# A change to a kernel

A Trainium2 kernel in Tile. Each change is traced through the code before it is run; then its result is given, and at the end why.

## The inputs

From the reference program:

~~~python
D_MODEL = 2048
BATCH = 1
SEQ = 512
DEPTH = 1
CHUNK = 64
Q_BLOCK = 128
EPS = 1e-6
SB_HEADS = 8
SB_HEAD_DIM = 128
SB_WIDTH = SB_HEADS * SB_HEAD_DIM
MLA_HEADS = 8
MLA_NOPE_DIM = 128
MLA_ROPE_DIM = 64
MLA_QK_DIM = MLA_NOPE_DIM + MLA_ROPE_DIM
MLA_V_DIM = 128
MLA_WIDTH = MLA_HEADS * MLA_V_DIM
Q_LORA_RANK = 512
KV_LORA_RANK = 256
ROPE_THETA = 10000.0
D_MIX = SB_WIDTH + MLA_WIDTH
IN_SPLITS = (SB_WIDTH, SB_WIDTH, SB_WIDTH, SB_WIDTH,
             Q_LORA_RANK, KV_LORA_RANK, MLA_ROPE_DIM, MLA_WIDTH)
D_IN = sum(IN_SPLITS)
kernel_name = 'hybrid_stickbreak_mla_block'
_drawn_inputs = setup_inputs
def setup_inputs(seed: int = 0) -> dict:
    key = jax.random.key(seed)
    ks = jax.random.split(key, 12)
    f32 = jnp.float32
    x = jax.random.normal(ks[0], (BATCH, SEQ, D_MODEL), f32)
    positions = jnp.broadcast_to(jnp.arange(SEQ, dtype=jnp.int32)[None, :], (BATCH, SEQ))
    pre_norm_w = 1.0 + 0.05 * jax.random.normal(ks[1], (DEPTH, D_MODEL), f32)
    w_in = jax.random.normal(ks[2], (DEPTH, D_MODEL, D_IN), f32) * D_MODEL ** -0.5
    q_norm_w = 1.0 + 0.05 * jax.random.normal(ks[3], (DEPTH, Q_LORA_RANK), f32)
    w_q_up = jax.random.normal(ks[4], (DEPTH, Q_LORA_RANK, MLA_HEADS * MLA_QK_DIM), f32) * Q_LORA_RANK ** -0.5
    kv_norm_w = 1.0 + 0.05 * jax.random.normal(ks[5], (DEPTH, KV_LORA_RANK), f32)
    w_kv_up = jax.random.normal(ks[6], (DEPTH, KV_LORA_RANK, MLA_HEADS * (MLA_NOPE_DIM + MLA_V_DIM)), f32) * KV_LORA_RANK ** -0.5
    w_out = jax.random.normal(ks[7], (DEPTH, D_MIX, D_MODEL), f32) * D_MIX ** -0.5
    post_norm_w = 1.0 + 0.05 * jax.random.normal(ks[8], (DEPTH, D_MODEL), f32)
    return {'x': x, 'positions': positions, 'pre_norm_w': pre_norm_w, 'w_in': w_in,
            'q_norm_w': q_norm_w, 'w_q_up': w_q_up, 'kv_norm_w': kv_norm_w, 'w_kv_up': w_kv_up,
            'w_out': w_out, 'post_norm_w': post_norm_w}
def setup_inputs(seed=0):
    import zlib
    import numpy as np
    out = dict(_drawn_inputs(seed))
    spreads = {}
    factors = {'q_norm_w': 8.0, 'kv_norm_w': 5.421}
    for name, (base, spread) in spreads.items():
        noise = np.random.default_rng([zlib.crc32(name.encode()), seed]).standard_normal(out[name].shape)
        drawn = base * np.exp(spread * noise) if base else spread * noise
        out[name] = __import__('jax').numpy.asarray(drawn.astype(out[name].dtype))
    for name, factor in factors.items():
        out[name] = (out[name] * factor).astype(out[name].dtype)
    return out
~~~

## The kernel

This version passes the check below.

~~~python
import math
from contextlib import ExitStack
import numpy as np
import concourse.bass as bass
import concourse.tile as tile
from concourse import mybir
from concourse._compat import with_exitstack
F32 = mybir.dt.float32
F32R = mybir.dt.float32r
BF16 = mybir.dt.bfloat16
I32 = mybir.dt.int32
AF = mybir.ActivationFunctionType
ALU = mybir.AluOpType
AX = mybir.AxisListType
PSUM = bass.MemoryType.PSUM
P = 128
S = 512
D = 2048
NK = D // P
NB = S // P
H = 8
EPS = 1e-6
NEG = -1.0e30
SB_SCALE = 1.0 / math.sqrt(128.0)
MLA_SCALE = 1.0 / math.sqrt(192.0)
MAGIC = 12582912.0
TWO_PI = 2.0 * math.pi
SIN_MAX = 3.1415925
SLOTS = {"g": 46, "q4": 4, "row": 6, "tr": 4, "t": 4, "gt": 2, "mv": 4, "qrt": 8}
N_RAW = 2
N_WARM = 10
N_HI = 3
def _bits(v, n):
    m, e = math.frexp(v)
    return math.ldexp(float(round(math.ldexp(m, n))), e - n)
def _parts(v, widths):
    out = []
    for n in widths:
        c = _bits(v, n)
        out.append(c)
        v -= c
    out.append(v)
    return out
@with_exitstack
def block(ctx: ExitStack, tc: tile.TileContext, a: dict):
    nc = tc.nc
    act, dve, pool, pe = nc.scalar, nc.vector, nc.gpsimd, nc.tensor
    const = ctx.enter_context(tc.tile_pool(name="const", bufs=1))
    gen = ctx.enter_context(tc.tile_pool(name="gen", bufs=1))
    dram = ctx.enter_context(tc.tile_pool(name="dram", bufs=1, space=bass.MemoryType.DRAM))
    ring = ctx.enter_context(tc.tile_pool(name="ring", bufs=N_RAW))
    tiny = ctx.enter_context(tc.tile_pool(name="tiny", bufs=16))
    psum = ctx.enter_context(tc.tile_pool(name="psum", bufs=4, space=PSUM))
    def g(name, dt=F32, tag="g"):
        return gen.tile([P, S], dt, tag=tag, name=name, bufs=SLOTS[tag])
    def bank(name, dt=F32):
        return psum.tile([P, S], dt, tag="ps", name=name, bufs=4)
    def zbank(name, dt=F32):
        return psum.tile([P, S], dt, tag="z", name=name, bufs=2)
    def tbank(name, dt=F32):
        return psum.tile([P, S], dt, tag="t", name=name, bufs=2)
    def sm(name):
        return g(name, tag="row")[:, :P]
    def tn(name, n=1):
        return tiny.tile([P, n], F32, tag="tiny", name=name)
    def load(out, in_):
        tc.keep_in_program_order(nc.sync.dma_start(out=out, in_=in_))
    def tokens(t, b):
        return t[:, b * P:(b + 1) * P]
    def split(hi, lo, src, scale=None, pin=False):
        if scale is None:
            i = act.copy(out=hi, in_=src)
            if pin:
                tc.keep_in_program_order(i)
            dve.tensor_tensor(out=lo, in0=src, in1=hi.bitcast(F32), op=ALU.subtract)
        else:
            act.activation(out=hi, in_=src, func=AF.Copy, scale=scale)
            dve.scalar_tensor_tensor(out=lo, in0=src, scalar=scale, in1=hi.bitcast(F32), op0=ALU.mult, op1=ALU.subtract)
    def weights(src, n):
        raw = ring.tile([P, 1024], F32, tag="raw", name="raw", bufs=N_RAW)
        load(out=raw[:, :n], in_=src)
        hi = ring.tile([P, 1024], F32R, tag="whi", name="whi", bufs=N_HI)
        lo = ring.tile([P, 1024], F32R, tag="wlo", name="wlo", bufs=N_HI)
        split(hi[:, :n], lo[:, :n], raw[:, :n])
        return hi, lo
    def small_weights(src, n, pin=False):
        raw = ring.tile([P, 768], F32, tag="mraw", name="mraw", bufs=1)
        pool.dma_start(out=raw[:, :n], in_=src)
        hi = ring.tile([P, 768], F32R, tag="mhi", name="mhi", bufs=1)
        lo = ring.tile([P, 768], F32R, tag="mlo", name="mlo", bufs=1)
        split(hi[:, :n], lo[:, :n], raw[:, :n], pin=pin)
        return hi, lo
    def mm(out, lhsT, rhs, start, stop, **kw):
        tc.keep_in_program_order(pe.matmul(out=out, lhsT=lhsT, rhs=rhs, start=start, stop=stop, **kw))
    def transpose(out, in_, identity):
        tc.keep_in_program_order(pe.transpose(out, in_, identity))
    def mm3(out, sth, stl, mvh, mvl, first, last, **kw):
        mm(out, sth, mvh, first, False, **kw)
        mm(out, sth, mvl, False, False, **kw)
        mm(out, stl, mvh, False, last, **kw)
    pre_w = const.tile([P, NK], F32, name="pre_w")
    nc.scalar.dma_start(out=pre_w, in_=a["pre_w"])
    mhalf = const.tile([P, NB], F32, name="mhalf")
    pool.memset(mhalf, -0.5)
    zero = const.tile([P, 1], F32, name="zero")
    pool.memset(zero, 0.0)
    warm = tn("warm")
    act.activation(out=warm, in_=zero, func=AF.Square)
    ones = const.tile([P, P], F32, name="ones")
    pool.memset(ones, 1.0)
    ident = const.tile([P, P], F32, name="ident")
    pool.affine_select(out=ident, in_=ones, compare_op=ALU.is_equal, fill=0.0, base=0, pattern=[[-1, P]], channel_multiplier=1)
    ident_r = const.tile([P, P], F32R, name="ident_r")
    zeros = sm("zeros")
    pool.memset(zeros, 0.0)
    m_sb = const.tile([P, P], F32, name="m_sb")
    pool.affine_select(out=m_sb, in_=zeros, compare_op=ALU.is_gt, fill=NEG, base=0, pattern=[[-1, P]], channel_multiplier=1)
    rstd_bc = const.tile([P, S], F32, name="rstd_bc")
    def rms_factor(name, ss, n, cols):
        m = tn(name + "_m", cols)
        dve.tensor_scalar(out=m, in0=ss, scalar1=1.0 / n, scalar2=EPS, op0=ALU.mult, op1=ALU.add)
        r = const.tile([P, cols], F32, name=name)
        pool.tensor_tensor(out=r, in0=m, in1=mhalf[:, :cols], op=ALU.pow)
        return r
    idle = g("idle", BF16)
    dve.memset(idle, 0.0)
    wb = zbank("warm_ps")
    for _ in range(N_WARM):
        mm(wb, idle[:, :P], idle, True, True)
    hh, hl = [], []
    ssx = const.tile([P, NB, 4], F32, name="ssx")
    x_pieces = [(b, i) for b in range(NB) for i in range(4)]
    def load_h(k, cuts=(slice(0, S),)):
        xk = g(f"xt{k}")
        hi, lo = g(f"hh{k}", F32R), g(f"hl{k}", F32R)
        hh.append(hi)
        hl.append(lo)
        for c in cuts:
            load(out=xk[:, c], in_=a["xt"][k][:, c])
            split(hi[:, c], lo[:, c], xk[:, c], scale=pre_w[:, k:k + 1])
            yield
    def square_x(n):
        for b, i in x_pieces[:n]:
            xx = g(f"xs{b}_{i}")
            load(out=xx, in_=a["x"][b * P:(b + 1) * P, i * S:(i + 1) * S])
            act.activation(out=xx, in_=xx, func=AF.Square, accum_out=ssx[:, b, i:i + 1])
        del x_pieces[:n]
    def group_proj(src, width, banks, first=False):
        cuts = [(0, 1), (1, 2)] if first else [(0, 2)]
        cuts += [(k, k + 2) for k in range(2, NK, 2)]
        for k0, k1 in cuts:
            parts = []
            if first:
                parts = [load_h(k, (slice(0, 256), slice(256, S)) if k == 0 else (slice(0, S),)) for k in range(k0, k1)]
                for p_ in parts:
                    next(p_)
            i, o = k0 // 2, (k0 % 2) * width
            wh, wl = weights(src[i, :, o:o + (k1 - k0) * width], (k1 - k0) * width)
            for p_ in parts:
                next(p_, None)
            for k in range(k0, k1):
                c = slice((k - k0) * width, (k - k0 + 1) * width)
                if first and k == 0:
                    for st, mv in ((hh, wh), (hl, wh), (hh, wl)):
                        for b in range(NB):
                            mm(banks[b][:, :width], tokens(st[k], b), mv[:, c], st is hh and mv is wh, False)
                    continue
                for b in range(NB):
                    mm3(banks[b][:, :width], tokens(hh[k], b), tokens(hl[k], b), wh[:, c], wl[:, c], k == 0, k == NK - 1)
                    yield
            if first and k0 >= 4:
                square_x(3)
    def column_proj(t, out):
        for half in range(2):
            wh, wl = weights(a["w_t"][t, half], 1024)
            for j in range(8):
                k = half * 8 + j
                c = slice(j * P, (j + 1) * P)
                mm3(out, wh[:, c], wl[:, c], hh[k], hl[k], k == 0, k == NK - 1)
                yield
    cq_banks = [zbank("cq") for _ in range(2)] + [tbank("cq") for _ in range(2)]
    for _ in group_proj(a["w_cq"], 512, cq_banks, first=True):
        pass
    pos_i = tiny.tile([P, NB], I32, tag="tinyi", name="pos_i", bufs=1)
    pool.dma_start(out=pos_i, in_=a["pos"])
    pos = tn("pos", NB)
    tc.keep_in_program_order(dve.tensor_copy(out=pos, in_=pos_i))
    freq = sm("freq")[:, :32]
    pool.dma_start(out=freq, in_=a["freq"])
    ang = sm("ang")
    for b in range(NB):
        tc.keep_in_program_order(dve.tensor_scalar(out=ang[:, b * 32:(b + 1) * 32], in0=freq, scalar1=pos[:, b:b + 1], scalar2=None, op0=ALU.mult))
    def rounded(src, scale, name):
        t = sm(name)
        dve.tensor_scalar(out=t, in0=src, scalar1=scale, scalar2=MAGIC, op0=ALU.mult, op1=ALU.add)
        dve.tensor_scalar(out=t, in0=t, scalar1=-MAGIC, scalar2=None, op0=ALU.add)
        return t
    def fma(out, x, c, y):
        dve.scalar_tensor_tensor(out=out, in0=x, scalar=c, in1=y, op0=ALU.mult, op1=ALU.add)
    def turns(n, unit, name):
        c1, c2, c3 = _parts(math.fmod(unit / TWO_PI, 1.0), (12, 12))
        t = sm(name)
        dve.tensor_scalar(out=t, in0=n, scalar1=c1, scalar2=None, op0=ALU.mult)
        w = rounded(t, 1.0, name + "w")
        dve.tensor_tensor(out=t, in0=t, in1=w, op=ALU.subtract)
        fma(t, n, c2, t)
        fma(t, n, c3, t)
        return t
    def reduced(r, name):
        w = rounded(r, 1.0 / TWO_PI, name)
        for p_ in _parts(TWO_PI, (12, 12)):
            fma(r, w, -p_, r)
    big = rounded(ang, 2.0 ** -20, "big")
    fma(ang, big, -2.0 ** 20, ang)
    f1 = turns(big, 2.0 ** 20, "f1")
    mid = rounded(ang, 2.0 ** -8, "mid")
    fma(ang, mid, -2.0 ** 8, ang)
    f2 = turns(mid, 2.0 ** 8, "f2")
    dve.tensor_tensor(out=f1, in0=f1, in1=f2, op=ALU.add)
    reduced(ang, "w1")
    fma(ang, f1, TWO_PI, ang)
    reduced(ang, "w2")
    dve.tensor_scalar(out=ang, in0=ang, scalar1=SIN_MAX, scalar2=-SIN_MAX, op0=ALU.min, op1=ALU.max)
    sin = sm("sin")
    tc.keep_in_program_order(act.activation(out=sin, in_=ang, func=AF.Sin))
    neg = sm("neg")
    dve.tensor_scalar(out=neg, in0=ang, scalar1=-1.0, scalar2=None, op0=ALU.mult)
    dve.tensor_tensor(out=ang, in0=ang, in1=neg, op=ALU.max)
    dve.tensor_scalar(out=ang, in0=ang, scalar1=-1.0, scalar2=math.pi / 2, op0=ALU.mult, op1=ALU.add)
    cos = sm("cos")
    act.activation(out=cos, in_=ang, func=AF.Sin)
    tabs = {}
    for nm, s in (("k", 1.0), ("q", MLA_SCALE)):
        ct = const.tile([P, NB, 2, 32], F32, name="cos_" + nm)
        st = const.tile([P, NB, 2, 32], F32, name="sin_" + nm)
        cv, sv = cos.rearrange("p (b f) -> p b f", b=NB), sin.rearrange("p (b f) -> p b f", b=NB)
        for half in range(2):
            dve.tensor_scalar(out=ct[:, :, half, :], in0=cv, scalar1=s, scalar2=None, op0=ALU.mult)
            dve.tensor_scalar(out=st[:, :, half, :], in0=sv, scalar1=s if half else -s, scalar2=None, op0=ALU.mult)
        tabs[nm] = (ct, st)
    ss = const.tile([P, NB], F32, name="ss")
    dve.tensor_reduce(out=ss, in_=ssx, axis=AX.X, op=ALU.add)
    rstd = rms_factor("rstd", ss, D, NB)
    rq_pos = const.tile([P, NB], F32, name="rq_pos")
    dve.tensor_scalar(out=rq_pos, in0=rstd, scalar1=SB_SCALE, scalar2=None, op0=ALU.mult)
    rq_neg = const.tile([P, NB], F32, name="rq_neg")
    dve.tensor_scalar(out=rq_neg, in0=rstd, scalar1=-SB_SCALE, scalar2=None, op0=ALU.mult)
    dve.tensor_copy(out=ident_r, in_=ident)
    q_w = const.tile([P, 4], F32, name="q_w")
    pool.dma_start(out=q_w, in_=a["q_w"])
    kv_w = const.tile([P, 2], F32, name="kv_w")
    pool.dma_start(out=kv_w, in_=a["kv_w"])
    def latent(banks, n, width, name):
        ssl = const.tile([P, NB], F32, name=name + "ss")
        cs = []
        for b in range(NB):
            c = g(f"{name}{b}")
            dve.tensor_scalar(out=c[:, :width], in0=banks[b][:, :width], scalar1=rstd[:, b:b + 1], scalar2=None, op0=ALU.mult)
            junk = g("junk", tag="tr")
            act.activation(out=junk[:, :n], in_=c[:, :n], func=AF.Square, accum_out=ssl[:, b:b + 1])
            cs.append(c)
        return cs, ssl
    def latent_scale(cs, r, n):
        for b in range(NB):
            dve.tensor_scalar(out=cs[b][:, :n], in0=cs[b][:, :n], scalar1=r[:, b:b + 1], scalar2=None, op0=ALU.mult)
    def latent_t(cs, c, new_bank, w, name):
        tp = new_bank("tpc")
        for b in range(NB):
            transpose(tokens(tp, b), cs[b][:, c * P:(c + 1) * P], ident)
        hi, lo = g(f"{name}h{c}", F32R), g(f"{name}l{c}", F32R)
        split(hi, lo, tp, scale=w[:, c:c + 1])
        return hi, lo
    done = {}
    def gate(t, name):
        ps = bank("gps")
        yield from column_proj(t, ps)
        gr = g(name, tag="gt")
        dve.tensor_tensor(out=gr, in0=ps, in1=rstd_bc, op=ALU.mult)
        sg = g("sg", tag="tr")
        act.activation(out=sg, in_=gr, func=AF.Sigmoid)
        dve.tensor_tensor(out=gr, in0=gr, in1=sg, op=ALU.mult)
        return gr
    def sb_values(grp):
        banks = [bank(f"v{grp}_{b}") for b in range(NB)]
        yield from group_proj(a["w_v"][grp], S, banks)
        out = []
        for b in range(NB):
            hi, lo = g(f"vh{grp}_{b}", F32R), g(f"vl{grp}_{b}", F32R)
            split(hi, lo, banks[b], scale=rstd[:, b:b + 1])
            out.append((hi, lo))
        return out
    def sb_queries(h):
        ps = bank("qp")
        yield from column_proj(h * 3, ps)
        qh, ql = g("qh", F32R, "q4"), g("ql", F32R, "q4")
        split(qh, ql, ps)
        return qh, ql
    def sb_keys(h):
        ps = bank("kp")
        yield from column_proj(h * 3 + 1, ps)
        kr = g("kr", tag="tr")
        dve.tensor_tensor(out=kr, in0=ps, in1=rstd_bc, op=ALU.mult)
        kh, kl = g("kh", F32R, "q4"), g("kl", F32R, "q4")
        split(kh, kl, kr)
        return kh, kl
    order = list(range(H, 2 * H)) + list(range(H))
    msplit = []
    last_mixed = {}
    def split_mixed():
        n = len(msplit)
        if n == 2 * H:
            return
        i = order[n]
        tag = "qrt" if n < 4 else "g"
        hi, lo = g(f"mxh{i}", F32R, tag), g(f"mxl{i}", F32R, tag)
        if i == H - 1:
            mx = last_mixed[0]
        else:
            mx = g("mx", tag="mv")
            pool.dma_start(out=mx, in_=mixed[i])
        split(hi, lo, mx)
        msplit.append((hi, lo))
    def out_mm(ps, b, c, wh, wl):
        mh, ml = msplit[c]
        mm3(ps, tokens(mh, b), tokens(ml, b), wh, wl, c == 0, c == 15)
    ssy = [const.tile([P, 5], F32, name=f"ssy{b}") for b in range(NB)]
    ypw = [[] for _ in range(NB)]
    y_tags = iter(["q4"] * 4 + ["row"] * 6 + ["gt"] * 2 + ["tr"] * 5)
    def out_piece(b, ps, pw):
        n = len(ypw[b])
        w = ps.shape[1]
        junk = zbank("junk")
        act.activation(out=junk[:, :w], in_=ps, func=AF.Square, scale=1.0 / math.sqrt(D), accum_out=ssy[b][:, n:n + 1])
        y = g(f"y{b}", tag=next(y_tags))[:, :w]
        dve.tensor_tensor(out=y, in0=ps, in1=pw, op=ALU.mult)
        ypw[b].append(y)
    def post_weight(gi):
        pw = g("pw", tag="tr")
        load(out=pw, in_=a["post_w"][0:1, gi * S:(gi + 1) * S].broadcast_to([P, S]))
        return pw
    w_tags = iter(["t"] * 4 + ["mv"] * 4 + ["g"] * 22)
    ws = []
    def resident_weights():
        raw = ring.tile([P, 1024], F32, tag="raw", name="raw", bufs=N_RAW)
        load(out=raw, in_=a["w_o"][3, len(ws) // 2])
        for j in range(2):
            hi, lo = g("woh", F32R, next(w_tags)), g("wol", F32R, next(w_tags))
            split(hi, lo, raw[:, j * S:(j + 1) * S])
            ws.append((hi, lo))
    def out_group(gi):
        banks = [bank(f"y{b}") for b in range(NB)]
        for i in range(8):
            wh, wl = weights(a["w_o"][gi, i], 1024)
            if i == 0:
                for _ in range(4):
                    split_mixed()
            if gi == 2 and i >= 3:
                resident_weights()
            for j in range(2):
                s_ = slice(j * S, (j + 1) * S)
                split_mixed()
                for b in range(NB):
                    out_mm(banks[b], b, i * 2 + j, wh[:, s_], wl[:, s_])
                    yield
        pw = post_weight(gi)
        for b in range(NB):
            out_piece(b, banks[b], pw)
    def filler():
        yield from group_proj(a["w_ckv"], 320, kv_banks)
        done["ckv",] = True
        for h in range(H):
            done["mgate", h] = yield from gate(24 + h, "mg")
        for h in range(H):
            if h % 4 == 0:
                done["v", h // 4] = yield from sb_values(h // 4)
            done["q", h] = yield from sb_queries(h)
            done["k", h] = yield from sb_keys(h)
            done["gate", h] = yield from gate(h * 3 + 2, "gt")
        for gi in range(3):
            yield from out_group(gi)
    steps = filler()
    taken = [0]
    def fill(n):
        for _ in range(n):
            next(steps, None)
        taken[0] += n
    def need(*key):
        while key not in done:
            fill(1)
        return done[key]
    def rotary_queries(grp, new_bank):
        ct, st = tabs["q"]
        shape = [P, 4, 2, 32]
        raw = ring.tile([P, 1024], F32, tag="raw", name="raw", bufs=N_RAW)
        load(out=raw, in_=a["w_qr"][grp])
        ws = []
        for i in range(2):
            tag = ("q4", "t")[grp]
            hi, lo = g("wqh", F32R, tag), g("wql", F32R, tag)
            split(hi, lo, raw[:, i * S:(i + 1) * S])
            ws.append((hi, lo))
        ps = [new_bank("qrp") for _ in range(2)]
        for c in range(4):
            if c == 0:
                fill(5)
            wh, wl = ws[c // 2]
            s_ = slice((c % 2) * 256, (c % 2 + 1) * 256)
            for b in range(NB):
                o = ps[b // 2][:, (b % 2) * 256:(b % 2 + 1) * 256]
                mm3(o, tokens(cq[c][0], b), tokens(cq[c][1], b), wh[:, s_], wl[:, s_], c == 0 and b % 2 == 0, c == 3 and b % 2 == 1,
                    skip_group_check=True)
        stacks = []
        for b in range(NB):
            x = ps[b // 2][:, (b % 2) * 256:(b % 2 + 1) * 256].rearrange("p (h s f) -> p h s f", h=4, s=2)
            uw = g("qru", tag="tr")
            u4, w4 = (uw[:, i * 256:(i + 1) * 256].rearrange("p (h s f) -> p h s f", h=4, s=2) for i in range(2))
            dve.tensor_tensor(out=u4, in0=x, in1=ct[:, b].unsqueeze(1).broadcast_to(shape), op=ALU.mult)
            dve.tensor_tensor(out=w4, in0=x[:, :, ::-1, :], in1=st[:, b].unsqueeze(1).broadcast_to(shape), op=ALU.mult)
            dve.tensor_tensor(out=uw[:, :256], in0=uw[:, :256], in1=uw[:, 256:], op=ALU.add)
            u3 = uw[:, :256].rearrange("p (h f) -> p h f", h=4)
            q2 = g("qst", F32R, "row")
            q4 = q2.rearrange("p (h s f) -> p h s f", h=4, s=2)
            split(q4[:, :, 0, :], q4[:, :, 1, :], u3)
            stacks.append(q2)
        return stacks
    def rotary_turn(stacks):
        out = []
        for h in range(4):
            tp = zbank("qtp", F32R)
            for b in range(NB):
                transpose(tokens(tp, b), tokens(stacks[b], h), ident_r)
            t = g("qrt", F32R, "qrt")
            act.copy(out=t, in_=tp.bitcast(F32))
            out.append(t)
            fill(2)
        return out
    cqs, ssq = latent(cq_banks, 512, 512, "cq")
    latent_scale(cqs, rms_factor("rcq", ssq, 512, NB), 512)
    kv_banks = [bank("ckv") for _ in range(NB)]
    fill(20)
    cq = []
    for c in range(4):
        cq.append(latent_t(cqs, c, tbank, q_w, "cqt"))
        fill(2)
    stacks = [rotary_queries(0, zbank), rotary_queries(1, tbank)]
    fill(2)
    qrs = rotary_turn(stacks[0])
    fill(4)
    qrs += rotary_turn(stacks[1])
    rb_ps = zbank("rb_ps")
    for b in range(NB):
        dg = sm("dg")
        dve.tensor_scalar(out=dg, in0=ident, scalar1=rstd[:, b:b + 1], scalar2=None, op0=ALU.mult)
        mm(tokens(rb_ps, b), ones, dg, True, True)
    act.copy(out=rstd_bc, in_=rb_ps)
    while ("ckv",) not in done:
        fill(1)
    ckvs, sskv = latent(kv_banks, 256, 320, "ckv")
    ct, st = tabs["k"]
    kst = []
    for b in range(NB):
        x = ckvs[b][:, 256:320].rearrange("p (s f) -> p s f", s=2)
        uw = g("kru", tag="tr")
        u, w = (uw[:, i * 64:(i + 1) * 64].rearrange("p (s f) -> p s f", s=2) for i in range(2))
        dve.tensor_tensor(out=u, in0=x, in1=ct[:, b], op=ALU.mult)
        dve.tensor_tensor(out=w, in0=x[:, ::-1, :], in1=st[:, b], op=ALU.mult)
        dve.tensor_tensor(out=u, in0=u, in1=w, op=ALU.add)
        ks = g("krs", F32R, "row")
        for i in range(2):
            split(ks[:, i * 64:(i + 1) * 64], ks[:, P + i * 64:P + (i + 1) * 64], uw[:, :64])
        kst.append(ks)
    latent_scale(ckvs, rms_factor("rckv", sskv, 256, NB), 256)
    def row_tiles(name):
        t0, t1, t2 = (g(name, tag="row") for _ in range(3))
        return [t0[:, 384:], t1[:, :256], t0[:, :384], t2]
    class Weighted:
        def __init__(self, rows, vals, c0):
            self.rows, self.vals, self.c0, self.av, self.t = rows, vals, c0, None, {}
        def turn(self, j):
            tp = tbank("tp")
            for b in range(j, NB):
                transpose(tokens(tp, b), self.rows[b][:, j * P:(j + 1) * P], ident)
            th, tl = g("th", F32R, "t"), g("tl", F32R, "t")
            if j == NB - 1:
                pool.memset(tokens(th, 2).bitcast(F32), 0.0)
                pool.memset(tokens(tl, 2).bitcast(F32), 0.0)
            split(th[:, j * P:], tl[:, j * P:], tp[:, j * P:])
            self.t[j] = th, tl
        def add(self, j):
            if j == 0:
                self.av = tbank("av")
            lo_col = min(j, 2) * P
            (th, tl), (vh, vl) = self.t.pop(j), self.vals[j]
            c = slice(self.c0, self.c0 + P)
            mm3(self.av[:, lo_col:], vh[:, c], vl[:, c], th[:, lo_col:], tl[:, lo_col:], j == 0, j == NB - 1)
        def finish(self, gt):
            out = g("mix", tag="tr")
            dve.tensor_tensor(out=out, in0=self.av, in1=gt, op=ALU.mult)
            return out
    def put_aside(i, t):
        pool.dma_start(out=mixed[i], in_=t)
    def mla_values(pair):
        wh, wl = small_weights(a["w_kvv"][pair], 512)
        out = []
        for b in range(NB):
            ps = zbank("mv")
            for c in range(2):
                s_ = slice(c * 256, (c + 1) * 256)
                mm3(ps[:, :256], tokens(ckv[c][0], b), tokens(ckv[c][1], b), wh[:, s_], wl[:, s_], c == 0, c == 1)
            v = g("mv", F32R, "mv")
            split(v[:, :256], v[:, 256:], ps[:, :256])
            out.append((v[:, :256], v[:, 256:]))
            fill(1)
        return out
    class Latent:
        def __init__(self, h):
            self.w = small_weights(a["w_head"][h], 768, pin=h == 0)
            self.qr = qrs[h]
        def queries(self):
            wh, wl = self.w
            ps = zbank("mqp")
            for c in range(4):
                s_ = slice(c * P, (c + 1) * P)
                mm3(ps, wh[:, s_], wl[:, s_], cq[c][0], cq[c][1], c == 0, c == 3)
            self.q = g("mqh", F32R, "q4"), g("mql", F32R, "q4")
            split(*self.q, ps, scale=MLA_SCALE)
        def keys(self):
            wh, wl = self.w
            ps = zbank("mkp")
            for c in range(2):
                s_ = slice(512 + c * P, 512 + (c + 1) * P)
                mm3(ps, wh[:, s_], wl[:, s_], ckv[c][0], ckv[c][1], c == 0, c == 1)
            self.k = g("mkh", F32R, "q4"), g("mkl", F32R, "q4")
            split(*self.k, ps)
            self.rows = row_tiles("p")
        def scores(self, b):
            (qh, ql), (kh, kl) = self.q, self.k
            n = (b + 1) * P
            w = max(n, 256)
            z = zbank("mz")
            mm3(z[:, :w], tokens(qh, b), tokens(ql, b), kh[:, :w], kl[:, :w], True, False)
            mm(z[:, :w], tokens(self.qr, b), krh[:, :w], False, False)
            mm(z[:, :w], tokens(self.qr, b), krl[:, :w], False, True)
            dve.memset(z[:64, n - 64:n], NEG)
            nm, sm_, ri = tn("nm"), tn("sm"), tn("ri")
            dve.tensor_reduce(out=nm, in_=z[:, :n], axis=AX.X, op=ALU.max, negate=True)
            p_ = self.rows[b]
            act.activation(out=p_, in_=z[:, :n], func=AF.Exp, bias=nm, accum_out=sm_)
            dve.reciprocal(out=ri, in_=sm_)
            dve.tensor_scalar(out=p_, in0=p_, scalar1=ri, scalar2=None, op0=ALU.mult)
    mixed = [dram.tile([P, S], F32, name=f"mixed{i}") for i in range(2 * H)]
    heads = {0: Latent(0)}
    fill(8)
    ktp = [zbank("ktp", F32R) for _ in range(2)]
    krt = []
    for i in range(2):
        for b in range(NB):
            transpose(tokens(ktp[i], b), tokens(kst[b], i), ident_r)
        t = g("krt", F32R)
        act.copy(out=t, in_=ktp[i].bitcast(F32))
        krt.append(t)
    krh, krl = krt
    ckv = []
    for c in range(2):
        fill(1)
        ckv.append(latent_t(ckvs, c, tbank, kv_w, "ckvt"))
    vals = {}
    for h in range(H + 1):
        cur = nxt = None
        if h < H:
            nxt = heads[h] if h in heads else heads.setdefault(h, Latent(h))
            nxt.queries()
        if h:
            cur = Weighted(heads[h - 1].rows, vals[(h - 1) // 2], ((h - 1) % 2) * P)
            cur.turn(0)
        if nxt:
            nxt.keys()
        else:
            fill(2)
        fill(2)
        if cur:
            cur.add(0)
            cur.turn(1)
        fill(2)
        if h == 0:
            fill(2)
        if nxt:
            nxt.scores(0)
            nxt.scores(1)
        else:
            fill(1)
        if cur:
            cur.add(1)
            cur.turn(2)
        fill(3)
        if nxt:
            nxt.scores(2)
        if cur:
            cur.add(2)
            cur.turn(3)
        fill(2)
        if nxt:
            nxt.scores(3)
        fill(1)
        if cur:
            cur.add(3)
            put_aside(H + h - 1, cur.finish(need("mgate", h - 1)))
        if h < H and h % 2 == 0:
            fill(2)
            vals[h // 2] = mla_values(h // 2)
            fill(2)
        fill(max(0, 4 * NK + NK * (h + 2) - taken[0]))
    for h in range(H):
        kh, kl = need("k", h)
        qh, ql = need("q", h)
        fill(4)
        rows = row_tiles("beta")
        for b in range(NB):
            n = (b + 1) * P
            w = max(n, 256)
            z = zbank("z")
            mm3(z[:, :w], tokens(qh, b), tokens(ql, b), kh[:, :w], kl[:, :w], True, True)
            dve.tensor_tensor(out=z[:, n - P:n], in0=z[:, n - P:n], in1=m_sb, op=ALU.add)
            keep, prod, beta = g("keep", tag="tr"), g("prod", tag="tr"), rows[b]
            act.activation(out=keep[:, :n], in_=z[:, :n], func=AF.Sigmoid, scale=rq_neg[:, b:b + 1])
            act.activation(out=beta, in_=z[:, :n], func=AF.Sigmoid, scale=rq_pos[:, b:b + 1])
            dve.tensor_tensor_scan(out=prod[:, :n][:, ::-1], data0=keep[:, :n][:, ::-1], data1=zero.broadcast_to([P, n]),
                                   initial=1.0, op0=ALU.mult, op1=ALU.add)
            dve.tensor_tensor(out=beta[:, :n - 1], in0=beta[:, :n - 1], in1=prod[:, 1:n], op=ALU.mult)
            fill((1, 3, 3, 7)[b])
        cur = Weighted(rows, need("v", h // 4), (h % 4) * P)
        for j in range(NB):
            cur.turn(j)
            fill(3)
            cur.add(j)
        out = cur.finish(need("gate", h))
        if h == H - 1:
            last_mixed[0] = out
        else:
            put_aside(h, out)
    for _ in steps:
        pass
    pw = post_weight(3)
    for i in range(5, 8):
        wh, wl = weights(a["w_o"][3, i], 1024)
        ws += [(wh[:, :S], wl[:, :S]), (wh[:, S:], wl[:, S:])]
    for b in range(NB):
        xs = []
        for i in range(2):
            if b % 2:
                xr = [g("xr"), g("xr")]
            else:
                xr = ring.tile([P, 1024], F32, tag="raw", name="xr", bufs=N_RAW)
                xr = [xr[:, :S], xr[:, S:]]
            for j in range(2):
                load(out=xr[j], in_=a["x"][b * P:(b + 1) * P, (2 * i + j) * S:(2 * i + j + 1) * S])
            xs += xr
        cuts = [slice(0, S)] if b < NB - 1 else [slice(0, 256), slice(256, S)]
        part = tn("part")
        for n, s_ in enumerate(cuts):
            ps = bank(f"y{b}")[:, :s_.stop - s_.start]
            for c in range(16):
                out_mm(ps, b, c, ws[c][0][:, s_], ws[c][1][:, s_])
            if n == len(cuts) - 1:
                dve.tensor_reduce(out=part, in_=ssy[b][:, :3 + n], axis=AX.X, op=ALU.add)
                dve.tensor_scalar(out=part, in0=part, scalar1=EPS, scalar2=None, op0=ALU.add)
            out_piece(b, ps, pw[:, s_])
        r2 = tn("r2")
        pool.tensor_tensor(out=r2, in0=ssy[b][:, 2 + len(cuts):3 + len(cuts)], in1=part, op=ALU.add)
        pool.tensor_tensor(out=r2, in0=r2, in1=mhalf[:, :1], op=ALU.pow)
        at = 0
        for i, y in enumerate(ypw[b]):
            w = y.shape[1]
            o = xs[at // S][:, at % S:at % S + w]
            if b == NB - 1 and i == 2:
                act.activation(out=y, in_=y, func=AF.Copy, scale=r2)
                pool.tensor_tensor(out=o, in0=y, in1=o, op=ALU.add)
            else:
                dve.scalar_tensor_tensor(out=o, in0=y, scalar=r2, in1=o, op0=ALU.mult, op1=ALU.add)
            (nc.sync, nc.scalar)[i % 2].dma_start(out=a["out"][b * P:(b + 1) * P, at:at + w], in_=o)
            at += w
def _layout(x, positions, pre_norm_w, w_in, q_norm_w, w_q_up, kv_norm_w, w_kv_up, w_out, post_norm_w):
    def c(v):
        return np.ascontiguousarray(v)
    x, pos = np.asarray(x)[0], np.asarray(positions)[0]
    w = np.asarray(w_in)[0].reshape(NK, P, -1)
    wq, wkv = np.asarray(w_q_up)[0].reshape(4, P, H, 192), np.asarray(w_kv_up)[0].reshape(2, P, H, 256)
    cols = []
    for h in range(H):
        cols += [h * P, 1024 + h * P, 3072 + h * P]
    cols += [4928 + h * P for h in range(H)]
    w_t = np.stack([w[:, :, o:o + P].reshape(2, 8, P, P).transpose(0, 2, 1, 3).reshape(2, P, 1024) for o in cols])
    def grouped(o, n):
        return w[:, :, o:o + n].reshape(8, 2, P, n).transpose(0, 2, 1, 3).reshape(8, P, 2 * n)
    w_head = np.concatenate([
        wq[..., :128].transpose(2, 1, 0, 3).reshape(H, P, 512),
        wkv[..., :128].transpose(2, 1, 0, 3).reshape(H, P, 256),
    ], axis=2)
    return {
        "xt": c(x.T.reshape(NK, P, S)),
        "x": c(x),
        "pos": c(pos.reshape(NB, P).T),
        "pre_w": c(np.asarray(pre_norm_w)[0].reshape(NK, P).T),
        "q_w": c(np.asarray(q_norm_w)[0].reshape(4, P).T),
        "kv_w": c(np.asarray(kv_norm_w)[0].reshape(2, P).T),
        "post_w": c(np.asarray(post_norm_w)),
        "w_t": c(w_t),
        "w_v": c(np.stack([grouped(2048, 512), grouped(2560, 512)])),
        "w_cq": c(grouped(4096, 512)),
        "w_ckv": c(grouped(4608, 320)),
        "w_qr": c(wq[..., 128:].reshape(4, P, 2, 256).transpose(2, 1, 0, 3).reshape(2, P, 1024)),
        "w_head": c(w_head),
        "w_kvv": c(wkv[..., 128:].reshape(2, P, 4, 256).transpose(2, 1, 0, 3).reshape(4, P, 512)),
        "w_o": c(np.roll(np.asarray(w_out)[0], 1024, axis=0).reshape(8, 2, P, 4, 512).transpose(3, 0, 2, 1, 4).reshape(4, 8, P, 1024)),
        "freq": c(np.broadcast_to(np.float32(10000.0) ** (-np.arange(0, 64, 2, dtype=np.float32) / np.float32(64)), (P, 32))),
    }
def kernel(**inputs):
    import concourse.bacc as bacc
    from concourse.bass_utils import run_bass_kernel_spmd
    arrays = _layout(**inputs)
    nc = bacc.Bacc("TRN2", target_bir_lowering=False, num_devices=1)
    aps = {n: nc.dram_tensor("in_" + n, v.shape, mybir.dt.from_np(v.dtype), kind="ExternalInput").ap() for n, v in arrays.items()}
    aps["out"] = nc.dram_tensor("out_0", (S, D), F32, kind="ExternalOutput").ap()
    with tile.TileContext(nc) as tc:
        block(tc, aps)
    r = run_bass_kernel_spmd(nc, [{"in_" + n: v for n, v in arrays.items()}], core_ids=[0])
    return r.results[0]["out_0"].reshape(1, S, D)
~~~

## The check

Each version is built for the chip and then run in the instruction-level simulator with its race detector on. The run must end, and the outputs must be finite and agree with the reference within bounds. A version can fail by a data race, a semaphore race, a deadlock, NaN or inf, wrong values, a read of memory that it has not written, or a refusal by the build. The simulator fills memory that was never written with NaN and refuses most reads of bytes that still belong to an earlier tile. Tile gives a tile its slot at its first write; tiles of one tag take their slots in the order in which the code first writes them, while other ready work may be reordered; a deadlock over slots is found when the kernel is built. The race detector takes semaphore waits and drains, with what follows from them, as order. Queue order serves between TensorE's matmuls and transposes, except in the row-tile case below; on another engine it does not order a compute instruction's write after an earlier compute instruction's read, whatever the distance. It also counts as data races, when nothing orders them, two engines on one PSUM bank and 32-partition quadrant, reads included; two matmuls from different row tiles of one tiling mode into one bank and quadrant; and two Pool instructions in which different Q7 cores both read or both write the same 16 partitions, the cores being counted from each operand's start partition. A wait on an engine's compute instruction covers its earlier compute instructions. Most reads of SBUF or PSUM bytes last written under another tensor's name are refused, padding included.

## Change 1, to the kernel above

~~~diff
--- before.py
+++ after.py
@@ -26,8 +26,8 @@
 MAGIC = 12582912.0
 TWO_PI = 2.0 * math.pi
 SIN_MAX = 3.1415925
-SLOTS = {"g": 46, "q4": 4, "row": 6, "tr": 4, "t": 4, "gt": 2, "mv": 4, "qrt": 8}
-N_RAW = 2
+SLOTS = {"g": 48, "q4": 4, "row": 6, "tr": 4, "t": 4, "gt": 2, "mv": 4, "qrt": 8}
+N_RAW = 4
 N_WARM = 10
 N_HI = 3
 def _bits(v, n):
@@ -324,29 +324,30 @@
         mh, ml = msplit[c]
         mm3(ps, tokens(mh, b), tokens(ml, b), wh, wl, c == 0, c == 15)
     ssy = [const.tile([P, 5], F32, name=f"ssy{b}") for b in range(NB)]
-    ypw = [[] for _ in range(NB)]
-    y_tags = iter(["q4"] * 4 + ["row"] * 6 + ["gt"] * 2 + ["tr"] * 5)
-    def out_piece(b, ps, pw):
-        n = len(ypw[b])
+    ypw = [{} for _ in range(NB)]
+    y_tags = iter(["q4"] * 4 + ["row"] * 6 + ["gt"] * 2 + ["tr"] * 4 + ["g"])
+    def square_sum(b, ps, junk):
+        n = pieces[b]
+        pieces[b] += 1
+        act.activation(out=junk, in_=ps, func=AF.Square, scale=1.0 / math.sqrt(D), accum_out=ssy[b][:, n:n + 1])
+    pieces = [0] * NB
+    def out_piece(b, at, ps, pw, junk=None):
         w = ps.shape[1]
-        junk = zbank("junk")
-        act.activation(out=junk[:, :w], in_=ps, func=AF.Square, scale=1.0 / math.sqrt(D), accum_out=ssy[b][:, n:n + 1])
+        square_sum(b, ps, (zbank("junk") if junk is None else junk)[:, :w])
         y = g(f"y{b}", tag=next(y_tags))[:, :w]
         dve.tensor_tensor(out=y, in0=ps, in1=pw, op=ALU.mult)
-        ypw[b].append(y)
-    def post_weight(gi):
-        pw = g("pw", tag="tr")
+        ypw[b][at] = y
+    def sum_piece(b, at, ps, u, pw, junk):
+        w = ps.shape[1]
+        y = g(f"y{b}", tag=next(y_tags))[:, :w]
+        dve.tensor_tensor(out=y, in0=ps, in1=u, op=ALU.add)
+        square_sum(b, y, junk[:, :w])
+        dve.tensor_tensor(out=y, in0=y, in1=pw, op=ALU.mult)
+        ypw[b][at] = y
+    def post_weight(gi, tag="tr"):
+        pw = g("pw", tag=tag)
         load(out=pw, in_=a["post_w"][0:1, gi * S:(gi + 1) * S].broadcast_to([P, S]))
         return pw
-    w_tags = iter(["t"] * 4 + ["mv"] * 4 + ["g"] * 22)
-    ws = []
-    def resident_weights():
-        raw = ring.tile([P, 1024], F32, tag="raw", name="raw", bufs=N_RAW)
-        load(out=raw, in_=a["w_o"][3, len(ws) // 2])
-        for j in range(2):
-            hi, lo = g("woh", F32R, next(w_tags)), g("wol", F32R, next(w_tags))
-            split(hi, lo, raw[:, j * S:(j + 1) * S])
-            ws.append((hi, lo))
     def out_group(gi):
         banks = [bank(f"y{b}") for b in range(NB)]
         for i in range(8):
@@ -354,17 +355,139 @@
             if i == 0:
                 for _ in range(4):
                     split_mixed()
-            if gi == 2 and i >= 3:
-                resident_weights()
+            if 4 <= 8 * gi + i < 12:
+                first_sums(8 * gi + i - 4)
             for j in range(2):
                 s_ = slice(j * S, (j + 1) * S)
                 split_mixed()
                 for b in range(NB):
                     out_mm(banks[b], b, i * 2 + j, wh[:, s_], wl[:, s_])
                     yield
+            if gi == 1 and i >= 4:
+                last_sum(2 * i - 8)
+                last_sum(2 * i - 7)
         pw = post_weight(gi)
         for b in range(NB):
-            out_piece(b, banks[b], pw)
+            out_piece(b, gi * S, banks[b], pw)
+    HALF = S // 2
+    sums = {}
+    w_sums = [dram.tile([4, P, 1024], F32, name=f"w_sums{n}") for n in range(4)]
+    def weight_sums(j):
+        i, c = j // 2, slice((j % 2) * S, (j % 2 + 1) * S)
+        b11, b12, b22, b21 = (g("wsum", tag="qrt") for _ in range(4))
+        for t, gi, k in ((b11, 2, 0), (b12, 3, 0), (b22, 3, 4), (b21, 2, 4)):
+            pool.dma_start(out=t, in_=a["w_o"][gi, k + i][:, c])
+        for n, (out, x, y) in enumerate(((b11, b12, b11), (b12, b22, b12), (b22, b22, b11), (b21, b21, b22))):
+            dve.tensor_tensor(out=out, in0=x, in1=y, op=ALU.subtract)
+            pool.dma_start(out=w_sums[n][i][:, c], in_=out)
+    def mixed_again(n):
+        t = g("mx", tag="mv")
+        pool.dma_start(out=t, in_=mixed[order[n]])
+        return t
+    def first_sums(j):
+        x, y = mixed_again(j), mixed_again(j + 8)
+        t, s4 = g("st", tag="tr"), g("st4", tag="tr")[:, :HALF]
+        s1, s2 = t[:, :HALF], t[:, HALF:]
+        dve.tensor_tensor(out=s1, in0=x[:, HALF:], in1=y[:, HALF:], op=ALU.add)
+        dve.tensor_tensor(out=s2, in0=s1, in1=x[:, :HALF], op=ALU.subtract)
+        dve.tensor_tensor(out=s4, in0=y[:, :HALF], in1=s2, op=ALU.subtract)
+        h12, l12, hl4 = g("s12h", F32R), g("s12l", F32R), g("s4", F32R)
+        split(h12, l12, t)
+        split(hl4[:, :HALF], hl4[:, HALF:], s4)
+        sums[j] = h12, l12, hl4
+    def last_sum(j):
+        x = mixed_again(j)
+        s3 = x[:, HALF:]
+        dve.tensor_tensor(out=s3, in0=x[:, :HALF], in1=s3, op=ALU.subtract)
+        split(msplit[j][0][:, HALF:], msplit[j][1][:, HALF:], s3)
+    def factor(which, j, r):
+        lo_, hi_ = slice(r * P, (r + 1) * P), slice(HALF + r * P, HALF + (r + 1) * P)
+        if which in ("S1", "S2"):
+            c = lo_ if which == "S1" else hi_
+            return sums[j][0][:, c], sums[j][1][:, c]
+        if which == "S4":
+            return sums[j][2][:, lo_], sums[j][2][:, hi_]
+        k, c = {"A11": (0, lo_), "S3": (0, hi_), "A12": (8, lo_), "A22": (8, hi_)}[which]
+        return msplit[j + k][0][:, c], msplit[j + k][1][:, c]
+    def product(banks, which, srcs, start, stop):
+        for i in range(4):
+            wh, wl = weights(srcs[i], 1024)
+            for j in (2 * i, 2 * i + 1):
+                s_ = slice((j % 2) * S, (j % 2 + 1) * S)
+                for r in range(2):
+                    mm3(banks[r], *factor(which, j, r), wh[:, s_], wl[:, s_], start and j == 0, stop and j == 7,
+                        skip_group_check=True)
+                    yield
+    def last_columns():
+        w11, w21, w22 = ([a["w_o"][gi, k + i] for i in range(4)] for gi, k in ((2, 0), (2, 4), (3, 4)))
+        x = [bank("sx") for _ in range(2)]
+        yield from product(x, "A11", w11, True, False)
+        s1 = [g("s1", tag="t") for _ in range(2)]
+        s15 = [g("s15", tag="t") for _ in range(2)]
+        for r in range(2):
+            act.copy(out=s1[r], in_=x[r])
+        z = [zbank("sz") for _ in range(2)]
+        yield from product(z, "S1", w_sums[0], True, True)
+        for r in range(2):
+            dve.tensor_tensor(out=s15[r], in0=z[r], in1=s1[r], op=ALU.add)
+        y = [tbank("sy") for _ in range(2)]
+        yield from product(y, "S2", w_sums[2], True, True)
+        for r in range(2):
+            dve.tensor_tensor(out=s1[r], in0=y[r], in1=s1[r], op=ALU.add)
+            dve.tensor_tensor(out=s15[r], in0=y[r], in1=s15[r], op=ALU.add)
+        pw2, pw3 = post_weight(2, "mv"), post_weight(3, "mv")
+        junk = g("junk", tag="mv")
+        v = [bank("sv") for _ in range(2)]
+        yield from product(v, "S3", w_sums[1], True, False)
+        for r in range(2):
+            sum_piece(2 + r, 3 * S, v[r], s15[r], pw3, junk)
+        yield from product(v, "A22", w_sums[3], False, True)
+        for r in range(2):
+            sum_piece(2 + r, 2 * S, v[r], s1[r], pw2, junk)
+        kept = []
+        for i in range(4):
+            raw = ring.tile([P, 1024], F32, tag="raw", name="raw", bufs=N_RAW)
+            load(out=raw, in_=w22[i])
+            for j in range(2):
+                hi, lo = g("woh", F32R, ("g", "qrt")[j]), g("wol", F32R, ("g", "qrt")[j])
+                split(hi, lo, raw[:, j * S:(j + 1) * S])
+                kept.append((hi, lo))
+        yield from product(x, "A12", w21, False, True)
+        for r in range(2):
+            out_piece(r, 2 * S, x[r], pw2, junk)
+        for b in (2, 3):
+            residual(b)
+        for b in (0, 1):
+            cuts = [slice(0, S)] if b == 0 else [slice(0, 256), slice(256, S)]
+            for s_ in cuts:
+                ps = zbank("sp")[:, :s_.stop - s_.start]
+                for j in range(8):
+                    mm3(ps, *factor("S4", j, b), kept[j][0][:, s_], kept[j][1][:, s_], j == 0, j == 7)
+                    yield
+                sum_piece(b, 3 * S + s_.start, ps, s15[b][:, s_], pw3[:, s_], junk)
+            residual(b, b == 1)
+    def residual(b, tail=False):
+        xs = []
+        for i in range(4):
+            xr = g("xr")
+            load(out=xr, in_=a["x"][b * P:(b + 1) * P, i * S:(i + 1) * S])
+            xs.append(xr)
+        n = pieces[b]
+        part = tn("part")
+        dve.tensor_reduce(out=part, in_=ssy[b][:, :n - 1], axis=AX.X, op=ALU.add)
+        dve.tensor_scalar(out=part, in0=part, scalar1=EPS, scalar2=None, op0=ALU.add)
+        r2 = tn("r2")
+        pool.tensor_tensor(out=r2, in0=ssy[b][:, n - 1:n], in1=part, op=ALU.add)
+        pool.tensor_tensor(out=r2, in0=r2, in1=mhalf[:, :1], op=ALU.pow)
+        for i, (at, y) in enumerate(sorted(ypw[b].items())):
+            w = y.shape[1]
+            o = xs[at // S][:, at % S:at % S + w]
+            if tail and i == 2:
+                act.activation(out=y, in_=y, func=AF.Copy, scale=r2)
+                pool.tensor_tensor(out=o, in0=y, in1=o, op=ALU.add)
+            else:
+                dve.scalar_tensor_tensor(out=o, in0=y, scalar=r2, in1=o, op0=ALU.mult, op1=ALU.add)
+            (nc.sync, nc.scalar)[i % 2].dma_start(out=a["out"][b * P:(b + 1) * P, at:at + w], in_=o)
     def filler():
         yield from group_proj(a["w_ckv"], 320, kv_banks)
         done["ckv",] = True
@@ -376,8 +499,9 @@
             done["q", h] = yield from sb_queries(h)
             done["k", h] = yield from sb_keys(h)
             done["gate", h] = yield from gate(h * 3 + 2, "gt")
-        for gi in range(3):
+        for gi in range(2):
             yield from out_group(gi)
+        yield from last_columns()
     steps = filler()
     taken = [0]
     def fill(n):
@@ -628,6 +752,10 @@
                                    initial=1.0, op0=ALU.mult, op1=ALU.add)
             dve.tensor_tensor(out=beta[:, :n - 1], in0=beta[:, :n - 1], in1=prod[:, 1:n], op=ALU.mult)
             fill((1, 3, 3, 7)[b])
+        if h < H - 1:
+            weight_sums(h)
+        if h == H // 2:
+            weight_sums(H - 1)
         cur = Weighted(rows, need("v", h // 4), (h % 4) * P)
         for j in range(NB):
             cur.turn(j)
@@ -636,49 +764,9 @@
         out = cur.finish(need("gate", h))
         if h == H - 1:
             last_mixed[0] = out
-        else:
-            put_aside(h, out)
+        put_aside(h, out)
     for _ in steps:
         pass
-    pw = post_weight(3)
-    for i in range(5, 8):
-        wh, wl = weights(a["w_o"][3, i], 1024)
-        ws += [(wh[:, :S], wl[:, :S]), (wh[:, S:], wl[:, S:])]
-    for b in range(NB):
-        xs = []
-        for i in range(2):
-            if b % 2:
-                xr = [g("xr"), g("xr")]
-            else:
-                xr = ring.tile([P, 1024], F32, tag="raw", name="xr", bufs=N_RAW)
-                xr = [xr[:, :S], xr[:, S:]]
-            for j in range(2):
-                load(out=xr[j], in_=a["x"][b * P:(b + 1) * P, (2 * i + j) * S:(2 * i + j + 1) * S])
-            xs += xr
-        cuts = [slice(0, S)] if b < NB - 1 else [slice(0, 256), slice(256, S)]
-        part = tn("part")
-        for n, s_ in enumerate(cuts):
-            ps = bank(f"y{b}")[:, :s_.stop - s_.start]
-            for c in range(16):
-                out_mm(ps, b, c, ws[c][0][:, s_], ws[c][1][:, s_])
-            if n == len(cuts) - 1:
-                dve.tensor_reduce(out=part, in_=ssy[b][:, :3 + n], axis=AX.X, op=ALU.add)
-                dve.tensor_scalar(out=part, in0=part, scalar1=EPS, scalar2=None, op0=ALU.add)
-            out_piece(b, ps, pw[:, s_])
-        r2 = tn("r2")
-        pool.tensor_tensor(out=r2, in0=ssy[b][:, 2 + len(cuts):3 + len(cuts)], in1=part, op=ALU.add)
-        pool.tensor_tensor(out=r2, in0=r2, in1=mhalf[:, :1], op=ALU.pow)
-        at = 0
-        for i, y in enumerate(ypw[b]):
-            w = y.shape[1]
-            o = xs[at // S][:, at % S:at % S + w]
-            if b == NB - 1 and i == 2:
-                act.activation(out=y, in_=y, func=AF.Copy, scale=r2)
-                pool.tensor_tensor(out=o, in0=y, in1=o, op=ALU.add)
-            else:
-                dve.scalar_tensor_tensor(out=o, in0=y, scalar=r2, in1=o, op0=ALU.mult, op1=ALU.add)
-            (nc.sync, nc.scalar)[i % 2].dma_start(out=a["out"][b * P:(b + 1) * P, at:at + w], in_=o)
-            at += w
 def _layout(x, positions, pre_norm_w, w_in, q_norm_w, w_q_up, kv_norm_w, w_kv_up, w_out, post_norm_w):
     def c(v):
         return np.ascontiguousarray(v)
@@ -718,7 +806,7 @@
     import concourse.bacc as bacc
     from concourse.bass_utils import run_bass_kernel_spmd
     arrays = _layout(**inputs)
-    nc = bacc.Bacc("TRN2", target_bir_lowering=False, num_devices=1)
+    nc = bacc.Bacc("TRN2", target_bir_lowering=False, num_devices=1, dynamic_dma_scratch_size=4096)
     aps = {n: nc.dram_tensor("in_" + n, v.shape, mybir.dt.from_np(v.dtype), kind="ExternalInput").ap() for n, v in arrays.items()}
     aps["out"] = nc.dram_tensor("out_0", (S, D), F32, kind="ExternalOutput").ap()
     with tile.TileContext(nc) as tc:
~~~

### Trace

**Step 1. The hunks.**
- `SLOTS["g"]` goes 46→48 and `N_RAW` 2→4.
- `ypw` becomes dicts keyed by column. `y_tags` is recut, `square_sum` and `sum_piece` are new, and `post_weight` takes a tag. `resident_weights`, `w_tags` and `ws` go.
- `out_group` calls `first_sums` (tags mv, tr, g) and `last_sum` (mv, rewriting msplit halves).
- New: `weight_sums` (qrt, DRAM `w_sums`), `factor`, `product`, `last_columns` (PSUM ps, z, t) and `residual`.
- `filler` runs two groups and then `last_columns`. The head loop calls `weight_sums`, and `put_aside(7)` is now unconditional. The old tail goes.
- `dynamic_dma_scratch_size=4096` is added.

**Step 2. Does SBUF still fit?** Growth is 2·2048 for g and 2·4096 for raw, 12288 bytes. The Trainium skill's SBUF page puts the descriptor carveout at 16 KiB per partition; 16384−4096 = 12288. The listed tags total 160 KiB, ring 49 KiB, const and tiny about 9 KiB, scratch 4 KiB: about 222 of 224. Close, but the net change is exactly zero if the argument counts bytes per partition. The added Pool DMAs move 128 rows of one 2 KiB run, no finer than the existing `mixed` transfers. How the builder treats a 4096 ring is not printed.

**Step 3. Is the algebra right?** Let A11, A12 be tokens 0–255 with features `msplit` 0–7 and 8–15; A21, A22 are tokens 256–511. B11, B21 are column group 2, B12, B22 group 3.
`weight_sums`: b11 = B12−B11 = T1; b12 = B22−B12 = T3; b22 = B22−T1 = T2; b21 = B21−T2 = −T4. They go to `w_sums` 0, 1, 2, 3.
`first_sums`: s1 = A21+A22, s2 = s1−A11, s4 = A12−s2. `last_sum`: A11−A21.
`last_columns`: x = P1. s15 = S1·T1+P1. With y = S2·T2, s1 = P1+P6 and s15 = P1+P5+P6. v = S3·T3, so v+s15 = C22, stored for blocks 2, 3 at 3S. v −= A22·T4, and v+s1 = C21 at 2S. x += A12·B21 = C11. S4·B22+s15 = C12. All four are Winograd's results.

**Step 4. Do the indices cover everything?** `weight_sums(h)` runs for h = 0..6, and 7 at h = 4; i = j//2 and two column halves fill all four rows. `first_sums` runs at 8·gi+i = 4..11, so j = 0..7. `last_sum` at gi = 1, i = 4..7 gives 0,1 … 6,7. `factor`'s r·128 offsets stay in each half. `w22` reads `w_o[3,4..7]`, matching `msplit` 8–15.

**Step 5. Is `mixed` written before it is reread?** In h = 7 the fills are 4+14+12 = 30, of which 16 finish the gate, leaving about 14 steps of `out_group(0)`: i = 1, eight splits, all MLA heads. `first_sums(0)` waits for i = 4, after `put_aside(7)` in trace order. The latest head, `mixed[7]`, is read by `first_sums(7)` at gi = 1, i = 3. `put_aside(h, out)` writes it first, and Tile tracks the DRAM tile.

**Step 6. Does `last_sum` clobber data still wanted?** It overwrites columns 256+ of `msplit[0..7]`. Their group 1 uses are c = 0..7, at i ≤ 3; the first overwrite follows i = 4. After that only "A11" (low half) and "S3" (high half) read them. The WAR against TensorE is a tracked tile dependency.

**Step 7. Slots in g.** `split_mixed` from n = 4 holds 12·2 = 24; `sums` holds 8·3 = 24. Total 48, exactly the new count. Older g tiles: hh/hl end with gate 7, and v of group 1 ends with head 7's `add(3)`. Before that `add`, only n = 4..7 (8 tiles) are traced: 32+8+8 = 48 even if hh/hl lingered. No earlier release waits on a later tile. The g half of `kept` (8) comes after S1 and S2 freed 16 tiles and S3 freed 8 more. The `xr` tiles (16) and one y fit as A12 and S4 release.

**Step 8. The other tags.** qrt: `weight_sums` takes 4 of 8, all before the eight `msplit` 0–3 tiles; `kept`'s 8 follow S3, their last use. t: s1, s15 = 4 of 4. mv: pw2, pw3, junk = 3 of 4. y tiles: 4+4+2+2+2+1+2 = 17, and the list is 4+6+2+4+1 = 17. tr: by the last four y's, st, st4, mix and pw are done. raw: loads rotate over four. PSUM: x and v fill ps; z holds sz, then sp; t holds sy. No cycle appears.

**Step 9. PSUM accumulation across reads.** x is read by `act.copy` after A11 with stop False, then A12 adds with start False. v is read by DVE and later extended likewise. No other matmul starts in those banks meanwhile, so the bits stay set; the Trainium skill's PSUM page allows a synchronised read of a partial sum mid-group. Tile orders read against next write by bank. Both products pass `skip_group_check=True`. Whether the simulator objects to a read of an unstopped group is not in the printed lines.

**Step 10. DVE hazards and operand legality.** In `weight_sums`, n = 0 reads b12 and n = 1 overwrites it. Could that WAR on one queue be unordered? Tile records WAR on each tile and emits the wait. In-place operands coincide exactly. `sum_piece` has one PSUM input and SBUF u; Pool sees only SBUF. F32R factors all come through `split`, including the rewritten halves.

**Step 11. Tail.** `pieces` ends 4, 5, 4, 4 within ssy's 5 columns; `residual` sums n−1 and adds the last. For block 1, sorted keys are 0, 512, 1024, 1536, 1792, matching widths 512, 512, 512, 256, 256. All output columns are stored.

**Step 12. Accuracy.** Sums add at most four terms in fp32 and are split again into hi and lo, so error grows by a small factor. The bounds are not printed, but nothing suggests a gross loss.

**Step 13. Weighing.** No fault survives. The riskiest access is the mid-group PSUM read of x and v; its accumulation is kept by `start and j == 0` with start False and its order by bank tracking, but whether the simulator objects to it stays open. Next are the exact 48-slot fit and the smaller DMA ring. The forecast is a pass.

Verdict before the run: it passes the check (chance of passing: 79 in 100).

### Result

The version passed the check. It also gave the right result on a Trainium2 chip.

## Why change 1 passed

A near version deadlocked:

~~~text
DeadlockException: Deadlock detected!
Tile wsum_6073 (needed by I-6077, InstDMACopy from kernel.py::379) is waiting for a slot of tag 'qrt' of pool 'gen' (bufs=8); all of that tag's slots are held by mxh10_6046, mxh11_6052, mxh8_6034, mxh9_6040, mxl10_6047, mxl11_6053, mxl8_6035, mxl9_6041.
If the tiles on a line above must be live at the same time, raise bufs= for their tag or give some of them another tag.
  line 808, in kernel: with tile.TileContext(nc) as tc:
~~~

From that version to this one:

~~~diff
--- before.py
+++ after.py
@@ -416,5 +416,6 @@
                 s_ = slice((j % 2) * S, (j % 2 + 1) * S)
                 for r in range(2):
-                    mm3(banks[r], *factor(which, j, r), wh[:, s_], wl[:, s_], start and j == 0, stop and j == 7)
+                    mm3(banks[r], *factor(which, j, r), wh[:, s_], wl[:, s_], start and j == 0, stop and j == 7,
+                        skip_group_check=True)
                     yield
     def last_columns():
@@ -752,5 +753,8 @@
             dve.tensor_tensor(out=beta[:, :n - 1], in0=beta[:, :n - 1], in1=prod[:, 1:n], op=ALU.mult)
             fill((1, 3, 3, 7)[b])
-        weight_sums(h)
+        if h < H - 1:
+            weight_sums(h)
+        if h == H // 2:
+            weight_sums(H - 1)
         cur = Weighted(rows, need("v", h // 4), (h % 4) * P)
         for j in range(NB):
~~~

The easiest break was tag 'qrt', whose eight slots serve both `weight_sums` and the first four splits. In the near version `weight_sums(h)` also ran at h = 7.

There `need("k", 7)` returns with one of the gate's 16 steps taken. `fill(4)` and the fills 1+3+3+7 then add 18: fifteen finish the gate and three enter `out_group(0)`. By then `split_mixed` has written n = 0..3 under 'qrt', eight tiles, the `mxh8`..`mxl11` of the message. The next `wsum` tile finds no slot.

Those eight tiles are read by "A11" and "S3" in `last_columns`. "S3" comes after "S1", which reads `w_sums[0]`, including its row 3 that `weight_sums(7)` completes. So the release waits on the data that waits for the slot.

`if h < H - 1:` and `if h == H // 2:` move that call to h = 4. There, and at the last call, h = 6, the same count ends in `sb_queries` of the next head, before any `split_mixed`. At h = 4 two calls of four tiles follow each other, and their release needs only their own subtractions and DMAs.

The rule, tiles of one tag taking slots in written order, is the check's; the message names the holders. The added `skip_group_check=True` plays no part in this deadlock.

The trace in hindsight. Step 8 decided it: "all before the eight `msplit` 0–3 tiles" is true, but was asserted without counting the filler's position, and it did not follow the two calls at h = 4.

Step 5 is false in "of which 16 finish the gate": `need("k", 7)` has already taken one step, so 15 finish it and 15 enter `out_group(0)`. Eight splits still result.

Steps 2, 9 and 12 left doubts over unseen builder, simulator and bounds behaviour. The pass settles that the space fits, that the simulator accepts the mid-group reads with `skip_group_check=True`, and that the error is within bounds; the chip's right result covers the chip. Without that flag is not run.

To carry over. When a change lets a new tile share a tag with long-lived tiles that a generator writes, count the generator's steps to see which is written first, and whether the holders' last reader depends on the newcomer.
